# A change to a kernel

A Trainium2 kernel in Tile. Each change is traced through the code before it is run; then its result is given, and at the end why.

## The inputs

From the reference program:

~~~python
D_MODEL = 1024
BATCH = 1
SEQ = 512
DEPTH = 2
GRID_W = 64
CTX_LEN = 256
NA_HEADS = 8
HEAD_DIM = 64
NA_WIDTH = NA_HEADS * HEAD_DIM
WIN_H = 8
WIN_W = 16
SG_GROUPS = 4
SG_CHUNK = 128
SG_WIDTH = 512
D_FF = 2816
ROPE_THETA = 10000.0
EPS = 1e-6
N_MOD = 9
Q0, K0, V0 = 0, NA_WIDTH, 2 * NA_WIDTH
U0 = 3 * NA_WIDTH
VS0 = U0 + SG_WIDTH
G0 = VS0 + SG_WIDTH
IN_COLS = G0 + 2 * D_MODEL
kernel_name = "hybrid_na_gmlp_macaron_dit"
_drawn_inputs = setup_inputs
def setup_inputs(seed: int = 0) -> dict:
    key = jax.random.key(seed)
    ks = jax.random.split(key, 24)
    f32 = jnp.float32
    nrm = lambda k, shape, s: jax.random.normal(k, shape, f32) * s
    D, L = D_MODEL, DEPTH
    return {
        "x": nrm(ks[0], (BATCH, SEQ, D), 1.0),
        "c": nrm(ks[1], (BATCH, D), 1.0),
        "ctx": nrm(ks[2], (BATCH, CTX_LEN, D), 1.0),
        "c_ctx": nrm(ks[3], (D,), 1.0),
        "w_ada": nrm(ks[4], (L, D, N_MOD * D), 0.5 * D ** -0.5),
        "b_ada": nrm(ks[5], (L, N_MOD * D), 0.02),
        "norm_g": 1.0 + nrm(ks[6], (L, 3, D), 0.02),
        "w_ff1_up": nrm(ks[7], (L, D, 2 * D_FF), D ** -0.5),
        "w_ff1_down": nrm(ks[8], (L, D_FF, D), D_FF ** -0.5),
        "w_in": nrm(ks[9], (L, D, IN_COLS), D ** -0.5),
        "b_gate": nrm(ks[10], (L, 2 * D), 0.02),
        "rpb": nrm(ks[11], (L, NA_HEADS, 2 * WIN_H - 1, 2 * WIN_W - 1), 0.1),
        "ln_v_g": 1.0 + nrm(ks[12], (L, SG_WIDTH), 0.02),
        "ln_v_b": nrm(ks[13], (L, SG_WIDTH), 0.02),
        "w_s": nrm(ks[14], (L, SG_GROUPS, SG_CHUNK, SG_CHUNK), 0.5 * SG_CHUNK ** -0.5),
        "b_s": 1.0 + nrm(ks[15], (L, SG_GROUPS, SG_CHUNK), 0.02),
        "w_pa": nrm(ks[16], (L, NA_WIDTH, D), NA_WIDTH ** -0.5),
        "w_pb": nrm(ks[17], (L, SG_WIDTH, D), SG_WIDTH ** -0.5),
        "w_o": nrm(ks[18], (L, D, D), D ** -0.5),
        "w_ff2_up": nrm(ks[19], (L, D, 2 * D_FF), D ** -0.5),
        "w_ff2_down": nrm(ks[20], (L, D_FF, D), D_FF ** -0.5),
        "final_g": 1.0 + nrm(ks[21], (D,), 0.02),
    }
def setup_inputs(seed=0):
    import zlib
    import numpy as np
    out = dict(_drawn_inputs(seed))
    spreads = {}
    factors = {'ctx': 2.846,
     'norm_g': 7.295,
     'b_gate': 8.0,
     'rpb': 34.573,
     'ln_v_g': 31.945,
     'ln_v_b': 29.703,
     'b_s': 8.0,
     'final_g': 7.608}
    for name, (base, spread) in spreads.items():
        noise = np.random.default_rng([zlib.crc32(name.encode()), seed]).standard_normal(out[name].shape)
        drawn = base * np.exp(spread * noise) if base else spread * noise
        out[name] = __import__('jax').numpy.asarray(drawn.astype(out[name].dtype))
    for name, factor in factors.items():
        out[name] = (out[name] * factor).astype(out[name].dtype)
    return out
~~~

## The kernel

This version passes the check below. Parts that the changes do not touch are left out, as marked.

~~~python
import numpy as np
import concourse.bacc as bacc
import concourse.bass as bass
import concourse.tile as tile
from concourse import mybir
from concourse.bass_utils import run_bass_kernel_spmd
F32 = mybir.dt.float32
F32R = mybir.dt.float32r
AF = mybir.ActivationFunctionType
ALU = mybir.AluOpType
P = 128
D = 1024
KD = D // P
DEPTH = 2
NX = 512
NC = 256
T = NX + NC
GRID_W = 64
ROWS = NX // GRID_W
# ... lines 20 to 27 left out
LAST = (19, 3)
O_LAST = 3
MASKED = -1e30
BIG = 3e38
# ... lines 32 to 56 stand in the diff
BOTH = (CTX, LAT)
C_ADA = 0
C_NORM = DEPTH * N_MOD * KD
C_GATE = C_NORM + DEPTH * 3 * KD
C_FIN = C_GATE + DEPTH * 16
C_LNG = C_FIN + KD
# ... lines 63 to 66 left out
def token_order():
    t2 = np.arange(NX)
# ... lines 69 to 74 left out
def rope_tables():
    lat, _, _ = token_order()
    n_freq = HD // 4
    freqs = (np.float32(10000.0) ** (-np.arange(n_freq, dtype=np.float32) / np.float32(n_freq))).astype(np.float32)
    rows = (lat // GRID_W).astype(np.float32)
    cols = (lat % GRID_W).astype(np.float32)
    ang = np.concatenate([rows[None, :] * freqs[:, None], cols[None, :] * freqs[:, None]], 0).astype(np.float32)
    a64 = ang.astype(np.float64)
    return np.stack(
        [np.tile(np.cos(a64).astype(np.float32), (4, 1)), np.tile(np.sin(a64).astype(np.float32), (4, 1))], 1
    )
def bias_layout(rpb):
# ... lines 87 to 93 left out
    out = np.empty((HEADS, P, 3, 256), np.float32)
    for k, ok in enumerate(kinds):
        g = rpb[:, dr, np.clip(dc, 0, 2 * WIN_W - 2)]
        g = np.where(ok[None], g, np.float32(MASKED))
# ... lines 98 to 109 left out
def layout(inp):
# ... lines 111 to 119 left out
    d["first"] = a["w_ada"][0][:, :2 * D].reshape(KD, P, 2, KD, P).transpose(3, 1, 0, 2, 4).reshape(KD, P, 2048)
    cols = [
# ... lines 122 to 124 left out
    d["cols"] = np.concatenate(cols, 0).T
# ... lines 126 to 152 left out
    d["ol"] = np.concatenate(ol, 0)
    d["bt"] = np.concatenate([bias_layout(a["rpb"][l]) for l in range(DEPTH)], 0)
    ws = a["w_s"][:, :, chunk][:, :, :, chunk]
    d["ws"] = ws.transpose(0, 3, 1, 2).reshape(DEPTH, P, 512)
# ... lines 157 to 166 stand in the diff
    __slots__ = ("src", "n", "split", "raw", "hi", "lo")
    def __init__(self, src, n, split=True):
        self.src, self.n, self.split = src, n, split
        self.raw = self.hi = self.lo = None
# ... lines 171 to 183 stand in the diff
            moved = False
            if self.ready < self.loaded:
                u = self.units[self.ready]
                if not u.split:
                    self.ready += 1
                    moved = True
                elif self.hi_live < self.n_hi and most > 0:
                    most -= 1
# ... lines 192 to 198 stand in the diff
                    self.raw_live -= 1
                    self.ready += 1
                    moved = True
            if self.loaded < len(self.units) and self.raw_live < self.room:
                u = self.units[self.loaded]
                u.raw = pool.tile([P, 1024], F32, tag="wraw", bufs=self.n_raw, name="wraw")
                nc.sync.dma_start(out=u.raw[:, :u.n], in_=u.src[:, :u.n])
                self.raw_live += 1
                self.loaded += 1
                moved = True
            if not moved:
                return
    def take(self, units):
# ... lines 212 to 214 left out
        self.advance(max(0, self.used - self.ready))
        assert self.ready >= self.used, "weights not resident"
    def drop(self, units):
        for u in units:
            if u.split:
                self.hi_live -= 1
            else:
                self.raw_live -= 1
        self.advance(0)
class Core:
    def __init__(self, nc, tc, pools, A):
        self.nc, self.tc, self.A = nc, tc, A
        self.const, self.wts, self.big, self.tmp, self.psum, self.dram = pools
# ... lines 228 to 234 left out
        self.hold = False
    def t3(self, name, dt=F32):
        return self.big.tile([P, T], dt, tag="t3", bufs=self.n_t3, name=name)
    def ps(self, name="ps"):
        return self.psum.tile([P, 512], F32, tag="ps", bufs=8, name=name)
    def sm(self, n, name, bufs=4):
        return self.tmp.tile([P, n], F32, tag=name, bufs=bufs, name=name)
    def task(self, units, gen, own=False):
        self.tasks.append((units, gen, own))
    def background(self, gen):
        self.side.append(gen)
    def step(self):
        for side in (self.side2, self.side, self.side3):
            if side:
                try:
                    next(side[0])
# ... lines 251 to 255 left out
    def run(self):
        units = [u for us, _, _ in self.tasks for u in us]
        self.stream = Stream(self.nc, self.wts, units, self.n_raw, self.n_hi)
        for us, gen, own in self.tasks:
            if own:
                us = []
# ... lines 262 to 273 stand in the diff
        nc = self.nc
        wh, wl = w
        xh, xl = xs
        for g, (o, n) in enumerate(groups):
            nc.tensor.matmul(out[g][:, :n], lhsT=wh, rhs=xh[:, o:o + n], start=first, stop=False)
            nc.tensor.matmul(out[g][:, :n], lhsT=wh, rhs=xl[:, o:o + n], start=False, stop=False)
        for g, (o, n) in enumerate(groups):
            nc.tensor.matmul(out[g][:, :n], lhsT=wl, rhs=xh[:, o:o + n], start=False, stop=last)
    def block(self, out, groups, unit, ks, xs, every=4):
        n = len(ks)
        for i in range(n):
            w = (unit.hi[:, ks[i]:ks[i] + P], unit.lo[:, ks[i]:ks[i] + P])
            self.mm3(out, groups, w, xs[i], i == 0, i == n - 1)
            if (i + 1) % every == 0 and i + 1 < n:
                yield
    def setup(self):
# ... lines 290 to 298 stand in the diff
        nc.vector.memset(self.ones, 1.0)
        self.silu_c = const.tile([P, 16], F32, name="silu_c")
        nc.scalar.activation(out=self.silu_c, in_=self.cond, func=AF.Silu)
        nc.scalar.activation(out=self.sm(16, "nw")[:, :1], in_=self.ones[:, :1], func=AF.Sqrt)
        self.cond32 = self.t3("cond32")[:, :256]
# ... lines 304 to 307 left out
        self.scale1 = const.tile([P, KD], F32, name="scale1")
        nc.vector.tensor_scalar(
            out=self.scale1, in0=self.cols[:, C_ADA + KD:C_ADA + 2 * KD], scalar1=1.0, scalar2=None, op0=ALU.add
        )
        self.x = []
        for d in range(KD):
            x = self.t3("x")
            nc.sync.dma_start(out=x, in_=A["xt"][d])
            self.x.append(x)
        self.mods = [const.tile([P, N_MOD, 2, KD], F32, name=f"mods{l}") for l in range(DEPTH)]
        self.xs = self.dram.tile([KD, P, T], F32, name="xs")
        self.half_gate = const.tile([P, DEPTH * 16], F32, name="half_gate")
    def setup_late(self):
        nc = self.nc
        nc.vector.tensor_scalar(
            out=self.half_gate, in0=self.cols[:, C_GATE:C_GATE + DEPTH * 16], scalar1=0.5, scalar2=None, op0=ALU.mult
        )
    def large(self):
        return [self.const.tile([P, 1024], F32, tag=f"large{i}", name=f"large{i}") for i in range(3)]
    def tables(self):
        nc = self.nc
        *self.bt, self.rope = self.large()
        nc.sync.dma_start(out=self.rope, in_=self.A["rope"])
        for bt in self.bt:
            nc.gpsimd.memset(bt[:, 768:], 0.0)
    def conditions(self):
        nc = self.nc
        *self.condb, self.products = self.large()
        for c in range(2):
            nc.sync.dma_start(out=self.condb[c], in_=self.A["condb"][c])
# ... lines 338 to 340 left out
    def ada_units(self, l, idx):
        nc = self.nc
        m = self.mods[l][:, idx]
        def part(d, unit):
            for c, out in enumerate((self.products, unit.raw)):
                if c:
                    yield
                nc.vector.tensor_tensor_reduce(
                    out=out, in0=unit.raw, in1=self.condb[c], scale=1.0, scalar=0.0, op0=ALU.mult, op1=ALU.add,
                    accum_out=m[:, c, d:d + 1],
                )
            self.stream.drop([unit])
# ... lines 353 to 357 left out
        def start(d, unit):
            self.stream.take([unit])
            self.side3.append(part(d, unit))
        def post():
            b = self.cols[:, C_ADA + (l * N_MOD + idx) * KD:][:, :KD]
            for c in range(2):
                nc.vector.tensor_tensor(out=m[:, c], in0=m[:, c], in1=b, op=ALU.add)
            if idx % 3 == 1:
                g = self.cols[:, C_NORM + (l * 3 + idx // 3) * KD:][:, :KD]
                for c in range(2):
                    nc.vector.scalar_tensor_tensor(
                        out=m[:, c], in0=m[:, c], scalar=1.0, in1=g, op0=ALU.add, op1=ALU.mult
                    )
            if idx % 3 == 2:
                nc.vector.tensor_scalar(out=m, in0=m, scalar1=0.5, scalar2=None, op0=ALU.mult)
        units = [Unit(self.A["ada"][(l * N_MOD + idx - 2) * KD + d], 1024, split=False) for d in range(KD)]
        return [((l, idx), ([u], lambda d=d, u=u: start(d, u), True)) for d, u in enumerate(units)]
    def extras(self, n):
        self.owed += n
        while self.owed >= 1:
            self.owed -= 1
            if self.extra:
                self.task(*self.extra.pop(0)[1])
    def require(self, l, idx):
        while self.extra and self.extra[0][0] <= (l, idx):
            self.task(*self.extra.pop(0)[1])
# ... lines 384 to 386 left out
        self.task([], rest)
    def mod(self, l, idx, d, grp):
        assert (l, idx) in self.made, (l, idx)
        return self.mods[l][:, idx, int(grp[0] >= NX), d:d + 1]
    def square(self, box, d, grp, eng=None, merge=True):
        o, n = grp
        sq = self.t3("sq")[:, :n]
        x = self.x[d][:, o:o + n]
        if eng is None:
            self.nc.scalar.activation(out=sq, in_=x, func=AF.Square)
# ... lines 397 to 403 stand in the diff
    def rowsum(self, box, grp):
        n = grp[1]
        ps = self.ps("ss")
        tiles = box.pop(("sq", grp))
        for i, sq in enumerate(tiles):
            j = i % 4
            self.nc.tensor.matmul(
                ps[32 * j:32 * j + 32, :n], lhsT=self.ones[:, :32], rhs=sq, start=i < 4, stop=i + 4 >= len(tiles),
                skip_group_check=True, tile_position=(0, 32 * j),
            )
        return ps
    def rstd(self, box, grp, waits=(1, 1, 1), keep=False):
        nc = self.nc
        o, n = grp
        m = n // P
        for _ in range(waits[0]):
            yield None
        ss = self.rowsum(box, grp)
        rows = self.t3("rows")[:, :n]
        nc.scalar.copy(out=rows, in_=ss[:, :n])
        for _ in range(waits[1]):
            yield None
        ps = self.ps("st")
        for c in range(m):
            nc.tensor.matmul(ps[:, c:c + 1], lhsT=rows[:, c * P:(c + 1) * P], rhs=self.sel2[:, :1], start=True, stop=True)
        w = self.sm(16, "nw")
        v, r, q = w[:, :m], w[:, 4:4 + m], w[:, 8:8 + m]
        nc.vector.tensor_scalar(out=v, in0=ps[:, :m], scalar1=1.0 / D, scalar2=EPS, op0=ALU.mult, op1=ALU.add)
        nc.scalar.activation(out=r, in_=v, func=AF.Sqrt)
        nc.vector.reciprocal(out=r, in_=r)
        nc.vector.tensor_tensor(out=q, in0=r, in1=r, op=ALU.mult)
        nc.vector.tensor_tensor(out=q, in0=q, in1=v, op=ALU.mult)
        nc.vector.tensor_scalar(out=q, in0=q, scalar1=-0.5, scalar2=1.5, op0=ALU.mult, op1=ALU.add)
        nc.vector.tensor_tensor(out=r, in0=r, in1=q, op=ALU.mult)
        for _ in range(waits[2]):
            yield None
        pr = self.ps("rs")
        for c in range(m):
            nc.tensor.matmul(
                pr[:, c * P:(c + 1) * P], lhsT=r[:, c:c + 1].to_broadcast([P, P]), rhs=self.eye, start=True, stop=True
            )
        pr = pr[:, :n]
        if keep:
            rk = self.t3("rk")[:, :n]
            nc.scalar.copy(out=rk, in_=pr)
            pr = rk
        yield pr
    def norm(self, l, i, box, h, grp, waits=(1, 1, 1), keep=False):
        nc = self.nc
        o, n = grp
        for r in self.rstd(box, grp, waits, keep):
            yield
        hh, hl = h
        us = [None] * KD
        lag = 0 if keep else 1
        for d in range(KD + lag):
            if d < KD:
                us[d] = self.t3("nu")[:, :n]
                nc.vector.scalar_tensor_tensor(
                    out=us[d], in0=self.x[d][:, o:o + n], scalar=self.mod(l, 3 * i + 1, d, grp), in1=r, op0=ALU.mult,
                    op1=ALU.mult,
                )
                nc.scalar.activation(out=hh[d][:, o:o + n], in_=us[d], func=AF.Identity, bias=self.mod(l, 3 * i, d, grp))
            if keep:
# ... lines 468 to 474 stand in the diff
                us[e] = None
            if d == HOLD_END:
                self.hold = False
            yield
    def new_h(self):
        return [self.t3("hh", F32R) for _ in range(KD)], [self.t3("hl", F32R) for _ in range(KD)]
    def split(self, name, src, grps):
        nc = self.nc
        hi = self.t3(name + "h", F32R)
        lo = self.t3(name + "l", F32R)
# ... lines 485 to 490 left out
    def residual(self, l, idx, d, grp, ps):
        o, n = grp
        self.nc.vector.scalar_tensor_tensor(
            out=self.x[d][:, o:o + n], in0=ps[:, :n], scalar=self.mod(l, idx, d, grp), in1=self.x[d][:, o:o + n],
            op0=ALU.mult, op1=ALU.add,
        )
    def close(self, l, idx, units, xs, groups, box, after):
# ... lines 498 to 504 stand in the diff
                for d in range(KD):
                    ps = self.ps()
                    for k in range(ks):
                        i, c = divmod(d * ks + k, KD)
                        u = units[i]
                        if gi == 0 and u in left:
                            left.remove(u)
                            self.stream.take([u])
                        w = (u.hi[:, c * P:(c + 1) * P], u.lo[:, c * P:(c + 1) * P])
                        self.mm3([ps], [grp], w, xs[k](), k == 0, k == ks - 1)
                        if gi == len(groups) - 1 and c == KD - 1:
                            self.stream.drop([u])
                    self.residual(l, idx, d, grp, ps)
                    self.square(box, d, grp)
                    if gi == len(groups) - 1 and d >= HOLD:
                        self.hold = True
                    yield 2
            after(len(groups) - 1)
        self.task(units, gen, own=True)
    def opening(self, blocks, groups, h, done):
        def gen():
            out = [{} for _ in blocks]
            left = list(blocks)
            for gi, grp in enumerate(groups):
                self.drain_to(1 - gi)
# ... lines 530 to 537 stand in the diff
                        left.remove(u)
                        self.stream.take([u])
                    self.mm3([out[bi][grp]], [grp], (u.hi[:, k * P:(k + 1) * P], u.lo[:, k * P:(k + 1) * P]),
                             (h()[0][k], h()[1][k]), k == 0, k == KD - 1)
# ... lines 542 to 548 stand in the diff
        while len(self.side) > n:
            self.step()
    def ffn(self, l, f, groups, hbox, xgroups, box, after, start=False):
        A = self.A
        base = l * 2 + f
        idx = 6 * f + 2
        ups = [[Unit(A["up"][(base * NF + j) * 2 + s], 1024) for s in range(2)] for j in range(NF)]
        g = {}
        def act(j, out, grps):
            nc = self.nc
            s = self.t3("s")
            for gi, (o, n) in enumerate(grps):
                nc.scalar.activation(out=s[:, o:o + n], in_=out[0][gi][:, :n], func=AF.Silu)
                nc.vector.tensor_tensor(out=s[:, o:o + n], in0=s[:, o:o + n], in1=out[1][gi][:, :n], op=ALU.mult)
            g[j] = self.split("g", s, groups)
        outs = [[] for _ in range(NF)]
        def up(j):
            out = outs[j]
            def gen(u):
                ps = [self.ps() for _ in groups]
                yield from self.block(ps, groups, u, [k * P for k in range(KD)], list(zip(*hbox["h"])), UP_EVERY)
                out.append(ps)
                if len(out) == 2:
                    act(j, out, groups)
                yield
            for u in ups[j][1:] if j == 1 else ups[j]:
                self.task([u], lambda u=u: gen(u))
                self.extras(START_EXTRAS if start and j < 6 else EXTRAS[base])
        def first():
            def done(out):
                act(0, out[:2], groups)
                outs[1].append(out[2])
            self.opening(ups[0] + ups[1][:1], xgroups, lambda: hbox["h"], done)
        def begin():
# ... lines 583 to 585 left out
            def load(d):
                held[d] = [self.t3("ch") for _ in range(3)]
                for i, t in enumerate(held[d]):
                    n = min(KD - 3 * i, 3) * 256
                    nc.sync.dma_start(out=t[:, :n], in_=A["first"][d][:, 768 * i:768 * i + n])
            def raw(d):
                ch = held.pop(d)
                ps = self.ps("ada")
                for k in range(KD):
                    j = k % 4
                    nc.tensor.matmul(
                        ps[32 * j:32 * j + 32, :256], lhsT=self.cond32[:, 32 * k:32 * k + 32],
                        rhs=ch[k // 3][:, (k % 3) * 256:(k % 3) * 256 + 256], start=k < 4, stop=k >= 4,
                        skip_group_check=True, tile_position=(0, 32 * j),
                    )
                t = self.t3("adc")[:, :256]
                nc.scalar.copy(out=t, in_=ps[:, :256])
                held[d] = ps, t
            def fin(d):
                ps, t = held.pop(d)
                for i in range(2):
                    nc.tensor.matmul(
                        ps[:, 256 + 2 * i:258 + 2 * i], lhsT=t[:, i * P:(i + 1) * P], rhs=self.sel2, start=True, stop=True
                    )
                nc.vector.tensor_scalar(
                    out=self.mods[0][:, 0, :, d], in0=ps[:, 256:258], scalar1=self.cols[:, C_ADA + d:C_ADA + d + 1],
                    scalar2=None, op0=ALU.add,
                )
                nc.vector.tensor_scalar(
                    out=self.mods[0][:, 1, :, d], in0=ps[:, 258:260], scalar1=self.scale1[:, d:d + 1],
                    scalar2=self.cols[:, C_NORM + d:C_NORM + d + 1], op0=ALU.add, op1=ALU.mult,
                )
# ... lines 618 to 627 stand in the diff
                        self.square(box, d, grp, nc.vector if grp == CTX else None, False)
                hbox["h"] = self.new_h()
                norms = [self.norm(0, 0, box, hbox["h"], grp, (0, 1, 1), True) for grp in groups]
# ... lines 631 to 647 stand in the diff
                out = [[self.ps() for _ in groups] for _ in blocks]
                hh, hl = hbox["h"]
                load(3)
                for k in range(KD):
                    for i, (u, ps) in enumerate(zip(blocks, out)):
                        w = (u.hi[:, k * P:(k + 1) * P], u.lo[:, k * P:(k + 1) * P])
                        self.mm3(ps, groups, w, (hh[k], hl[k]), k == 0, k == KD - 1)
                        if i == 0 and k + 1 < KD:
                            fin(k + 1)
                            step()
                            step()
                    if k + 2 < KD:
                        raw(k + 2)
# ... lines 661 to 669 stand in the diff
                self.cond32 = None
                self.setup_late()
                self.conditions()
                self.silu_conditions()
            self.task(blocks, gen, own=True)
        def down(p):
# ... lines 676 to 678 left out
            for d in range(KD):
                u = Unit(A[f"dm{p}"][base * KD + d], m * P)
                def gen(d=d, u=u):
                    ps = [self.ps() for _ in groups]
                    yield from self.block(ps, groups, u, [k * P for k in range(m)], [g[f0 + k] for k in range(m)], DOWN_EVERY)
                    for gi, grp in enumerate(groups):
                        self.residual(l, idx, d, grp, ps[gi])
                    yield
                self.task([u], gen)
                if p < len(MAINS) - 1 or d < QUIET:
                    self.extras(EXTRAS[base] * DOWN_SHARE)
        if not start and self.extra:
            self.task([], lambda: self.conditions())
        j = 0
        for p, (f0, m) in enumerate(MAINS):
            while j <= f0 + m if p < len(MAINS) - 1 else j < NF:
                up(j) if j else begin() if start else first()
                if j == 0 and not start and self.extra:
                    self.task([], lambda: self.silu_conditions())
                j += 1
            down(p)
        self.require(*((l, 7) if f == 0 else (l + 1, 1)))
        units = [Unit(A["dl"][base * LAST[1] + k], 1024) for k in range(LAST[1])]
# ... lines 702 to 719 stand in the diff
        qgroups = groups if l == 0 else (LAT,)
        wide = T if l == 0 else NX
        win = A["win"][36 * l:36 * l + 36]
        unit = lambda i: Unit(win[i], 1024)
# ... lines 724 to 729 left out
        def rope(kind, g, out, grps):
            even, odd = out
            cos, sin = self.rope[:, :NX], self.rope[:, NX:]
            re, ro = self.t3("re"), self.t3("ro")
            cut = ROT * ROWS
            parts = ((0, NX, 0),) if kind == "k" else ((cut, NX - cut, 0), (0, cut, NX - cut))
            scale = HD ** -0.5 if kind == "q" else 1.0
            if len(grps) > 1:
                nc.scalar.activation(out=re[:, NX:], in_=even[1][:, :NC], func=AF.Copy, scale=scale)
                nc.scalar.activation(out=ro[:, NX:], in_=odd[1][:, :NC], func=AF.Copy, scale=scale)
            for dst, x0, x1, op in ((re, cos, sin, ALU.subtract), (ro, sin, cos, ALU.add)):
                for o, n, to in parts:
                    nc.vector.scalar_tensor_tensor(
                        out=dst[:, to:to + n], in0=even[0][:, o:o + n], scalar=scale, in1=x0[:, o:o + n], op0=ALU.mult,
                        op1=ALU.mult,
                    )
                yield
                b = self.t3("rb")[:, :NX]
                nc.vector.scalar_tensor_tensor(
                    out=b, in0=odd[0][:, :NX], scalar=scale, in1=x1, op0=ALU.mult, op1=ALU.mult
# ... lines 750 to 755 left out
            st["qk"][kind, g] = (re, ro)
        early = {}
        def qk(kind, g):
            us = [unit((0 if kind == "q" else 4) + 2 * g + s) for s in range(2)]
            grps = qgroups if kind == "q" else groups
            def gen():
                out = early.pop((kind, g), [])[:]
                for u in us[len(out):]:
                    ps = [self.ps() for _ in grps]
                    yield from self.block(ps, grps, u, ks, list(zip(*h())), EVERY[l])
                    out.append(ps)
# ... lines 767 to 779 stand in the diff
                u = us[k // 4]
                o = (k % 4) * 256
                wh, wl = u.hi[:, o:o + 256], u.lo[:, o:o + 256]
                for i, (t, w) in enumerate(((hh, wh), (hh, wl), (hl, wh))):
# ... lines 784 to 786 left out
        def values(g):
            us = [unit(8 + 2 * g + s) for s in range(2)]
            def gen():
                v = st["v"][g] = [self.t3("v", F32R) for _ in range(4)]
                for tc in range(T // P):
                    ps = self.ps()
                    by_token(us, lambda t: t[:, tc * P:(tc + 1) * P], ps, 0)
# ... lines 794 to 803 left out
            self.task(us, gen)
        def restack(head):
            g, hh = divmod(head, 4)
            out = []
            for kind, n in (("q", wide), ("k", T)):
                t = self.t3("rs")
                for i, src in enumerate(st["qk"][kind, g] * 2):
# ... lines 811 to 813 left out
            nc.sync.dma_start(out=bt[:, :768], in_=A["bt"][l * HEADS + head])
            return out
        def stacks(raw):
            q, k = raw
            qs, ka, kb = self.t3("qs", F32R), self.t3("ka", F32R), self.t3("kb", F32R)
# ... lines 819 to 823 left out
            nc.scalar.copy(out=ka, in_=k)
            nc.gpsimd.tensor_tensor(out=kb, in0=k, in1=ka.bitcast(F32), op=ALU.subtract)
            yield qs, ka, kb
        def keys(t, i):
            if i == 3:
                return t[:, :NX].rearrange("p (a b) -> p a b", b=P)[:, 0::3]
            return t[:, i * P:(i + 2) * P]
        def scores(item):
            head, lat, i = item["id"]
            qs, ka, kb = item["stack"]
            bt = self.bt[head % 2]
            ps = self.ps("sc")
# ... lines 836 to 845 stand in the diff
                q = qs[:, NX + i * P:NX + (i + 1) * P]
                n = 256
                for j, t in enumerate((ka, kb)):
                    nc.tensor.matmul(ps[:, :256], lhsT=q, rhs=t[:, NX:], start=j == 0, stop=j == 1)
                bias = bt[:, 768:].rearrange("p (a b) -> p a b", b=256)
            sp = self.tmp.tile([P, 512], F32, tag="sp", bufs=4, name="sp")
            w = self.sm(4, "sw", 6)
# ... lines 853 to 862 left out
        def shares(item):
            sp, n, w = item["p"], item["n"], item["w"]
            nc.vector.reciprocal(out=w[:, 2:3], in_=w[:, 1:2])
            nc.vector.tensor_scalar(out=sp[:, :n], in0=sp[:, :n], scalar1=w[:, 2:3], scalar2=None, op0=ALU.mult)
        def turn(item):
            sp, n = item["p"], item["n"]
            ps = self.ps("pt")
            for j in range(n // P):
                nc.tensor.transpose(ps[:, j * P:(j + 1) * P], sp[:, j * P:(j + 1) * P], self.eye)
# ... lines 872 to 880 left out
        def weighted(item):
# ... lines 882 to 888 left out
            for j, c in enumerate(chunks):
# ... lines 890 to 894 left out
            key = 2 * g + hh // 2
            if key not in st["oa"]:
                st["oa"][key] = self.t3("oa")
            oa = st["oa"][key]
# ... lines 899 to 902 left out
            if not lat:
                parts = ((0, P, NX + i * P),)
            elif i == 3:
                parts = ((0, cut, NX - cut), (cut, P - cut, 0))
# ... lines 907 to 912 left out
        def attention():
# ... lines 914 to 922 left out
            next(make)
            for _ in range(FIRST[1]):
                yield
            nxt = next(make)
# ... lines 927 to 976 left out
        def u_block(f):
            un = unit(12 + f)
            def gen():
# ... lines 980 to 991 left out
        def vs_half(half):
            us = [unit(16 + 2 * half + s) for s in range(2)]
            def gen():
# ... lines 995 to 1031 left out
        def gating():
# ... lines 1033 to 1063 left out
            nc.vector.tensor_tensor(out=r, in0=r, in1=q, op=ALU.mult)
            yield
            held = None
            for n in range(n_ch + 1):
                pair = None
                if n < n_ch:
                    t = self.t3("vn")
                    for half in range(2):
                        nc.vector.tensor_scalar(
                            out=t[:, 256 * half:256 * half + 256], in0=part(n, half), scalar1=ag[:, n, 0:1],
                            scalar2=r[:, n:n + 1], op0=ALU.subtract, op1=ALU.mult,
# ... lines 1075 to 1082 left out
        def gates(d):
            for s, un in enumerate((unit(20 + d), unit(28 + d))):
                def gen(s=s, un=un):
                    ps = [self.ps() for _ in qgroups]
                    yield from self.block(ps, qgroups, un, ks, list(zip(*h())), EVERY[l])
# ... lines 1088 to 1092 left out
                    t = self.t3("ga")
                    b = self.half_gate[:, l * 16 + 8 * s + d:][:, :1]
                    for gi, (o, n) in enumerate(qgroups):
                        nc.scalar.activation(out=t[:, o:o + n], in_=ps[gi][:, :n], func=AF.Tanh, bias=b, scale=0.5)
                    st["g", s, d] = t
                    yield
                self.task([un], gen)
# ... lines 1100 to 1102 left out
        def merge(d):
            un = Unit(A["pab"][l * KD + d], 1024)
            def gen():
                m = st["g", 0, d]
                for s in range(2):
                    ps = [self.ps() for _ in qgroups]
                    yield from self.block(ps, qgroups, un, ks[4 * s:4 * s + 4], st["ab"][4 * s:4 * s + 4], 2)
                    t = st.pop(("g", s, d))
                    for gi, (o, n) in enumerate(qgroups):
                        nc.vector.scalar_tensor_tensor(
                            out=t[:, o:o + n], in0=t[:, o:o + n], scalar=1.0, in1=ps[gi][:, :n], op0=ALU.add, op1=ALU.mult
# ... lines 1114 to 1118 left out
            self.task([un], gen)
        def project(d):
            un = Unit(A["om"][l * KD + d], (KD - O_LAST) * P)
            def gen():
                if d == 0:
                    self.x = [None] * KD
                for e in ([0, 1] if d == 0 else [d + 1] if d + 1 < KD else []):
                    self.x[e] = self.t3("x")
                    nc.gpsimd.dma_start(out=self.x[e][:, :wide], in_=self.xs[e][:, :wide])
                ps = [self.ps() for _ in qgroups]
                n = KD - O_LAST
                yield from self.block(ps, qgroups, un, ks[:n], [st["m"][k] for k in range(n)], 2)
                for gi, grp in enumerate(qgroups):
                    self.residual(l, 5, d, grp, ps[gi])
                yield
            self.task([un], gen)
        self.task([], lambda: self.tables())
        qk("k", 0)
        qk("q", 0)
        self.task([], lambda: spill())
        self.task([], lambda: gating_loads())
        values(0)
        self.task([], lambda: self.background(attention()))
# ... lines 1142 to 1144 left out
        self.task([], lambda: gating_setup())
# ... lines 1146 to 1149 left out
        self.task([], lambda: self.background(gating()))
        for d in range(KD):
            gates(d)
        self.task([], lambda: join())
        for d in range(KD):
            merge(d)
        for d in range(KD):
            project(d)
# ... lines 1158 to 1164 stand in the diff
            es.enter_context(tc.tile_pool(name="const", bufs=1)),
            es.enter_context(tc.tile_pool(name="wts", bufs=1)),
            es.enter_context(tc.tile_pool(name="big", bufs=1)),
            es.enter_context(tc.tile_pool(name="tmp", bufs=1)),
            es.enter_context(tc.tile_pool(name="psum", bufs=8, space=bass.MemoryType.PSUM)),
            es.enter_context(tc.tile_pool(name="dram", bufs=1, space=bass.MemoryType.DRAM)),
        ]
        core = Core(nc, tc, pools, A)
        core.n_t3 = 38
        core.n_raw, core.n_hi = 4, 4
        hbox, box = {}, {}
        with tc.manual_schedule():
            core.setup()
            core.extra = [s for l in range(DEPTH) for i in range(2 if l == 0 else 0, N_MOD) for s in core.ada_units(l, i)]
            def then(l, i, groups):
                def after(gi):
                    if gi == 0:
                        hbox["h"] = core.new_h()
                    core.background(core.norm(l, i, box, hbox["h"], groups[gi], WAITS[gi]))
                return after
            both = BOTH
            for l in range(DEPTH):
# ... lines 1187 to 1195 stand in the diff
    A = {n: nc.dram_tensor(n, a.shape, F32, kind="ExternalInput").ap() for n, a in d.items()}
    A["out"] = nc.dram_tensor("out", (KD, P, NX), F32, kind="ExternalOutput").ap()
    with tile.TileContext(nc) as tc:
        program(nc, tc, A)
    return run_bass_kernel_spmd(nc, [d], core_ids=[0]).results[0]["out"]
def kernel(**inputs):
    lat, _, _ = token_order()
    got = np.asarray(launch(layout(inputs))).reshape(D, NX)
    out = np.empty((1, NX, D), np.float32)
    out[0, lat] = got.T
    return out
~~~

## The check

Each version is built for the chip and then run in the instruction-level simulator with its race detector on. The run must end, and the outputs must be finite and agree with the reference within bounds. A version can fail by a data race, a semaphore race, a deadlock, NaN or inf, wrong values, a read of memory that it has not written, or a refusal by the build. The simulator fills memory that was never written with NaN and refuses most reads of bytes that still belong to an earlier tile. Tile gives a tile its slot at its first write; tiles of one tag take their slots in the order in which the code first writes them, while other ready work may be reordered; a deadlock over slots is found when the kernel is built. The race detector takes semaphore waits and drains, with what follows from them, as order. Queue order serves between TensorE's matmuls and transposes, except in the row-tile case below; on another engine it does not order a compute instruction's write after an earlier compute instruction's read, whatever the distance. It also counts as data races, when nothing orders them, two engines on one PSUM bank and 32-partition quadrant, reads included; two matmuls from different row tiles of one tiling mode into one bank and quadrant; and two Pool instructions in which different Q7 cores both read or both write the same 16 partitions, the cores being counted from each operand's start partition. A wait on an engine's compute instruction covers its earlier compute instructions. Most reads of SBUF or PSUM bytes last written under another tensor's name are refused, padding included.

## Change 1, to the kernel above

~~~diff
--- before.py
+++ after.py
@@ -32,25 +32,20 @@
 ROT = 8
 EVERY = (2, 3)
 LAG_T = 2
-LEAD = 2
-STEP_FIRST = 1
+LEAD = 3
 FIRST = (2, 1, 2)
 UP_EVERY = 2
 DOWN_EVERY = 2
-EXTRAS = (0.85, 0.7, 0.7, 0)
+EXTRAS = (0.88, 0.7, 0.8, 0)
 QUIET = 5
 START_EXTRAS = 1.05
 HOLD = 5
 WAITS_END = (1, 2, 3)
-BUSY = (1, 0, 1, 0)
-ROOM = (1, 2)
+AT_END = 5
 HOLD_END = 4
-POOL_LO = 2
 DOWN_SHARE = 0.5
-THIRD = (("q", 0), 0)
-POOL_HL = 0
 LAG_W = 4
-WAITS = ((1, 2, 3), (2, 2, 2))
+WAITS = ((1, 2, 3), (3, 2, 2))
 CTX = (NX, NC)
 HALVES = ((0, 256), (256, 256))
 LAT = (0, NX)
@@ -157,10 +152,9 @@
     row = lambda v: np.broadcast_to(v.reshape(DEPTH, 1, 512), (DEPTH, P, 512))
     d["bs"] = row(a["b_s"][:, :, chunk])
     d["rope"] = rope_tables().reshape(P, 1024)
-    pick = np.zeros((P, 10), np.float32)
-    for j in range(4):
-        for c in range(2):
-            pick[32 * j + c, 2 * j + c] = pick[32 * j + 2 + c, 2 * j + c] = pick[32 * j + c, 8 + c] = 1
+    pick = np.zeros((P, 2), np.float32)
+    for c in range(2):
+        pick[c::32, c] = 1
     d["eye"] = np.concatenate([np.eye(P, dtype=np.float32), pick], 1)
     return {k: np.ascontiguousarray(v) for k, v in d.items()}
 class Unit:
@@ -171,13 +165,9 @@
 class Stream:
     def __init__(self, nc, pool, units, n_raw, n_hi):
         self.nc, self.pool, self.units = nc, pool, units
-        self.n_raw, self.n_hi, self.room = n_raw, n_hi, n_raw
+        self.n_raw, self.n_hi, self.room = n_raw, n_hi, n_raw - 1
         self.loaded = self.ready = self.used = 0
-        self.raw_live = self.hi_live = self.splits = 0
-        self.busy = False
-    def pool_lo(self, u):
-        self.splits += 1
-        return self.busy or (POOL_LO and self.splits % POOL_LO == 0)
+        self.raw_live = self.hi_live = 0
     def advance(self, most=1):
         nc, pool = self.nc, self.pool
         while True:
@@ -192,7 +182,7 @@
                     u.hi = pool.tile([P, 1024], F32R, tag="whi", bufs=self.n_hi, name="whi")
                     u.lo = pool.tile([P, 1024], F32R, tag="wlo", bufs=self.n_hi, name="wlo")
                     nc.scalar.copy(out=u.hi[:, :u.n], in_=u.raw[:, :u.n])
-                    (nc.gpsimd if self.pool_lo(u) else nc.vector).tensor_tensor(
+                    nc.gpsimd.tensor_tensor(
                         out=u.lo[:, :u.n], in0=u.raw[:, :u.n], in1=u.hi[:, :u.n].bitcast(F32), op=ALU.subtract
                     )
                     self.hi_live += 1
@@ -262,12 +252,9 @@
             else:
                 self.stream.take(us)
             for n in gen() or ():
-                if not STEP_FIRST:
-                    self.stream.advance()
                 for _ in range(1 if n is None else n):
                     self.step()
-                if STEP_FIRST:
-                    self.stream.advance(0 if self.hold else 1)
+                self.stream.advance(0 if self.hold else 1)
             self.stream.drop(us)
         self.drain()
     def mm3(self, out, groups, w, xs, first, last):
@@ -290,9 +277,9 @@
         nc, A, const = self.nc, self.A, self.const
         self.cond = const.tile([P, 16], F32, name="cond")
         nc.scalar.dma_start(out=self.cond, in_=A["cond"].rearrange("p k c -> p (k c)"))
-        eye = const.tile([P, P + 10], F32, name="eye")
+        eye = const.tile([P, P + 2], F32, name="eye")
         nc.scalar.dma_start(out=eye, in_=A["eye"])
-        self.eye, self.sel8, self.sel2 = eye[:, :P], eye[:, P:P + 8], eye[:, P + 8:]
+        self.eye, self.sel2 = eye[:, :P], eye[:, P:]
         self.cols = const.tile([P, C_ALL], F32, name="cols")
         nc.scalar.dma_start(out=self.cols, in_=A["cols"])
         self.ones = const.tile([P, P], F32, name="ones")
@@ -397,7 +384,7 @@
         else:
             eng.tensor_tensor(out=sq, in0=x, in1=x, op=ALU.mult)
         sums = box.setdefault(("sq", grp), [])
-        if not merge or d in (0, 3, 5, 7):
+        if not merge or d in (0, 3, 6, 7):
             sums.append(sq)
         else:
             self.nc.gpsimd.tensor_tensor(out=sums[-1], in0=sums[-1], in1=sq, op=ALU.add)
@@ -468,7 +455,7 @@
                 yield
             if d >= lag:
                 e = d - lag
-                (nc.gpsimd if POOL_HL == 2 or POOL_HL == 1 and n == 256 else nc.vector).scalar_tensor_tensor(
+                nc.vector.scalar_tensor_tensor(
                     out=hl[e][:, o:o + n], in0=us[e], scalar=self.mod(l, 3 * i, e, grp),
                     in1=hh[e][:, o:o + n].bitcast(F32), op0=ALU.add, op1=ALU.subtract,
                 )
@@ -498,7 +485,7 @@
         ks = len(xs)
         def gen():
             left = list(units)
-            self.stream.busy = True
+            self.nc.scalar.activation(out=self.sm(16, "nw")[:, :1], in_=self.ones[:, :1], func=AF.Sqrt)
             for gi, grp in enumerate(groups):
                 if gi:
                     after(gi - 1)
@@ -530,8 +517,7 @@
                 for o in out:
                     o[grp] = o[groups[0]][:, grp[0]:] if gi and groups == HALVES else self.ps()
                 pairs = [(bi, k) for bi in range(len(blocks)) for k in range(KD)]
-                if gi:
-                    pairs.sort(key=lambda p: p[1])
+                pairs.sort(key=(lambda p: p[1]) if gi else (lambda p: (p[0] > 1, p[1])))
                 for i, (bi, k) in enumerate(pairs):
                     u = blocks[bi]
                     if u in left:
@@ -542,7 +528,6 @@
                     if i % 2 == 1:
                         yield
             self.stream.drop(blocks)
-            self.stream.busy = False
             done([[o[g] for g in ((groups[0],) if groups == HALVES else sorted(groups))] for o in out])
         self.task(blocks, gen, own=True)
     def drain_to(self, n):
@@ -618,10 +603,10 @@
             def gen():
                 stream = self.stream
                 load(0)
-                stream.room = ROOM[0]
+                stream.room = 1
                 stream.advance(0)
                 load(1)
-                stream.room = ROOM[1]
+                stream.room = 2
                 stream.advance(0)
                 for d in range(KD):
                     for grp in groups:
@@ -631,17 +616,14 @@
                 step = lambda: [next(n) for n in norms]
                 step()
                 step()
-                stream.busy = BUSY[0]
                 stream.advance(1)
                 raw(0)
-                stream.busy = BUSY[1]
                 stream.advance(1)
                 step()
                 fin(0)
                 step()
                 step()
                 load(2)
-                stream.busy = BUSY[2]
                 raw(1)
                 stream.advance(1)
                 stream.take(blocks)
@@ -661,9 +643,8 @@
                     if k + 4 < KD:
                         load(k + 4)
                     elif k + 4 == KD:
-                        stream.room += 1
+                        stream.room = stream.n_raw - 1
                     yield 0
-                stream.busy = False
                 stream.drop(blocks)
                 act(0, out[:2], groups)
                 outs[1].append(out[2])
@@ -702,18 +683,49 @@
         self.close(l, idx, units, [lambda k=k: g[LAST[0] + k] for k in range(LAST[1])], xgroups, box, after)
     def finish(self, groups, box):
         nc = self.nc
-        def steps(grp):
+        first = {}
+        gain = lambda d: self.cols[:, C_FIN + d:C_FIN + d + 1]
+        def slot(d, grp):
+            i = d % 3
+            if i == 0:
+                first["t"] = self.t3("out")
+            return first["t"][:, 256 * i:256 * i + 256]
+        def out(d, grp):
             o, n = grp
-            for r in self.rstd(box, grp, WAITS_END):
-                yield
+            m = d % 3 + 1
+            if m == 3 or d == KD - 1:
+                nc.sync.dma_start(
+                    out=self.A["out"][d + 1 - m:d + 1, :, o:o + n].rearrange("k p t -> p k t"),
+                    in_=first["t"][:, :m * 256].rearrange("p (k t) -> p k t", t=256),
+                )
+        def scaled(d, grp, r):
+            o, n = grp
+            nc.vector.scalar_tensor_tensor(
+                out=slot(d, grp), in0=self.x[d][:, o:o + n], scalar=gain(d), in1=r, op0=ALU.mult, op1=ALU.mult
+            )
+            out(d, grp)
+        def steps(gi):
+            grp = o, n = groups[gi]
+            if gi == 0:
+                for r in self.rstd(box, grp, WAITS_END, True):
+                    yield
+                first["r"] = r
+                return
+            gen = self.rstd(box, grp, (1, 1, 1))
+            next(gen)
+            yield
+            next(gen)
+            for d in range(AT_END):
+                scaled(d, groups[0], first["r"])
+            yield
+            next(gen)
+            for d in range(AT_END, KD):
+                scaled(d, groups[0], first["r"])
+            yield
+            r = next(gen)
             for d in range(KD):
-                g = self.cols[:, C_FIN + d:C_FIN + d + 1]
-                nc.vector.scalar_tensor_tensor(
-                    out=self.x[d][:, o:o + n], in0=self.x[d][:, o:o + n], scalar=g, in1=r, op0=ALU.mult, op1=ALU.mult
-                )
-                nc.sync.dma_start(out=self.A["out"][d][:, o:o + n], in_=self.x[d][:, o:o + n])
-                yield
-        return lambda gi: self.background(steps(groups[gi]))
+                scaled(d, grp, r)
+        return lambda gi: self.background(steps(gi))
     def mixing(self, l, hbox, hgroups, xgroups, box, after):
         nc, A = self.nc, self.A
         groups = (LAT, CTX)
@@ -767,13 +779,13 @@
                     yield
                 self.side2.append(rope(kind, g, out, grps))
             if (kind, g) == ("k", 0):
-                third = unit(THIRD[1])
+                third = unit(0)
                 def done(out):
-                    early[THIRD[0]] = [out[2][:len(qgroups)]] if THIRD[0][0] == "q" else [out[2]]
+                    early["q", 0] = [out[2][:len(qgroups)]]
                     self.side2.append(rope(kind, g, out[:2], grps))
                 self.opening(us + [third], hgroups, h, done)
             else:
-                self.task(us[1:] if (kind, g) == THIRD[0] else us, gen)
+                self.task(us[1:] if (kind, g) == ("q", 0) else us, gen)
         def by_token(us, c, ps, at):
             hh, hl = h()
             for k in range(KD):
@@ -836,10 +848,10 @@
             if lat:
                 q = qs[:, i * P:(i + 1) * P]
                 n = 512
-                for j, t in enumerate((ka, kb)):
-                    nc.tensor.matmul(ps[:, :256], lhsT=q, rhs=keys(t, i), start=j == 0, stop=j == 1)
-                for j, t in enumerate((ka, kb)):
-                    nc.tensor.matmul(ps[:, 256:], lhsT=q, rhs=t[:, NX:], start=j == 0, stop=j == 1)
+                nc.tensor.matmul(ps[:, :256], lhsT=q, rhs=keys(ka, i), start=True, stop=False, skip_group_check=True)
+                nc.tensor.matmul(ps[:, 256:], lhsT=q, rhs=ka[:, NX:], start=False, stop=False, skip_group_check=True)
+                nc.tensor.matmul(ps[:, :256], lhsT=q[:64], rhs=keys(kb, i)[:64], start=False, stop=False, skip_group_check=True, tile_position=(0, 0))
+                nc.tensor.matmul(ps[:, 256:], lhsT=q[64:], rhs=kb[64:, NX:], start=False, stop=True, skip_group_check=True, tile_position=(64, 0))
                 kind = (1, 0, 0, 2)[i]
                 bias = bt[:, kind * 256:].rearrange("p (a b) -> p a b", b=256)[:, 0::3 - kind]
             else:
@@ -1158,7 +1170,7 @@
         us = [Unit(A["ol"][l * O_LAST + k], 1024) for k in range(O_LAST)]
         n = KD - O_LAST
         self.close(l, 5, us, [lambda k=k: st["m"][n + k] for k in range(O_LAST)], xgroups, box, after)
-def program(nc, tc, A):
+def program(nc, tc, A, stop=None, dbg=None):
     from contextlib import ExitStack
     with ExitStack() as es:
         pools = [
@@ -1187,9 +1199,16 @@
                 grps = (LAT, CTX) if l == 0 else (LAT,)
                 xgrps = both if l == 0 else HALVES
                 core.ffn(l, 0, (LAT, CTX), hbox, both, box, then(l, 1, both), start=l == 0)
+                if stop == "mix" and l == 0: break
                 core.mixing(l, hbox, both, xgrps, box, then(l, 2, xgrps))
+                if stop == "ffn2" and l == 0: break
                 after = then(1, 0, both) if l == 0 else core.finish(xgrps, box)
                 core.ffn(l, 1, grps, hbox, xgrps, box, after)
+                if stop == "l1" and l == 0: break
+            def dump():
+                for d in range(KD):
+                    nc.sync.dma_start(out=A["dbg"][d], in_=core.x[d])
+            if stop: core.task([], lambda: dump())
             core.run()
 def launch(d):
     nc = bacc.Bacc("TRN2", target_bir_lowering=False, num_devices=1)
~~~

### Trace

1. Hunks in order.
 - Constants: LEAD 2→3, EXTRAS, WAITS; AT_END is new; STEP_FIRST, BUSY, ROOM, POOL_LO, THIRD and POOL_HL go.
 - Layout: `pick` becomes [128,2], so "eye" is [128,130].
 - Stream: room becomes n_raw-1, `pool_lo` and `busy` go, and `u.lo` (tag wlo) is always written by gpsimd.
 - Run loop: step, then advance. Setup: eye tile P+2, `sel8` gone.
 - square: merge points (0,3,6,7). norm: `hl` on vector.
 - close: a scalar Sqrt into an "nw" tile. opening: new sort for gi=0. begin: literal rooms.
 - finish: rewritten with t3 "out" tiles and grouped DMAs.
 - mixing: THIRD replaced by literals.
 - scores: latent matmuls rearranged in one "ps" bank, with row tiles.
 - program: stop/dbg arguments.

2. Removed names. Is any still read? `pool_lo`, `busy`, BUSY, ROOM, THIRD, STEP_FIRST and POOL_HL have their printed uses removed in the same diff. `sel8` has no printed reader; `rstd` and `fin` use `self.sel2`. The left-out lines cannot be checked for them.

3. `pick[c::32, c] = 1` sets rows c, 32+c, 64+c, 96+c in column c. The old columns 8 and 9 had `pick[32*j+c, 8+c] = 1`, which are the same rows. The tile is P+2 wide and `eye[:, P:]` is two columns wide, so DMA and shapes agree.

4. Stream room. `begin` sets 1, then 2, then `stream.n_raw - 1` = 3; the old path was 1, 2, 2+1 = 3. The values match. `u.lo` on gpsimd reads `u.raw` and `u.hi` in SBUF, legal for Pool; all operands start at partition 0, so each Q7 core keeps its own 16 partitions.

5. square with d in (0,3,6,7): sums are {0,1,2}, {3,4,5}, {6}, {7}, four tiles. `rowsum` gives j=0..3, each with start true (i<4) and stop true (i+4>=4). Every quadrant is written, so the `rows` copy reads written PSUM. Those tiles use `(0, 32*j)`: one row group, four column groups, different quadrants.

6. close: the Sqrt writes `self.sm(16,"nw")[:, :1]` from `ones`, written in setup. Nobody reads the result; the slot is released and recycled among 4. It has the same form as the line in `setup`.

7. opening at gi=0: the sort key gives (0,0),(1,0),(0,1),(1,1),…,(1,7), then block 2. Takes come as block 0, block 1, block 2, in unit order. Could a matmul read an `hh[k]` not yet issued? `self.drain_to(1 - gi)` leaves at most one side generator at gi=0, so the first group's norm has been traced to its end. Each block has its own bank here, so interleaving does not clear another group's bits.

8. finish. gi=0: `rstd(..., True)` copies to `rk`, kept in `first["r"]`. gi=1 runs behind it in `self.side`. With waits (1,1,1) its yields are None, None, None, pr, matching the four `next(gen)` calls. Slots: d=0,1,2 fill one tile and send at d=2 with m=3 to out[0:3]; d=3,4 come before the yield, d=5 sends out[3:6]; d=6,7 send at d=7 with m=2 to out[6:8]. Each sent 256-column slice was written. The second half then starts a new tile at d=0. Rearranged shapes are [128,m,256] on both sides. All 16 pieces are sent once.

9. norm's `hl` on vector: us, hh and hl are SBUF, and the scalar is a [P,1] slice of mods; it was a vector line already under POOL_HL = 0. `stop` is None at the only call, so `dump` and the breaks are never taken.

10. LEAD = 3 is consumed in left-out attention lines; whether it presses on `sp` (bufs 4) or the eight banks cannot be told.

11. scores, latent branch. `ps = self.ps("sc")` is [128,512] fp32, exactly one 2 KiB bank. First matmul: ka into columns 0-255, start=True, clears the bank's bits and sets its own columns. Second: ka into 256-511, start=False; those bits are clear, so it overwrites. So far the bits work, and both have K=128, ordered by the queue.

12. Third: `lhsT=q[:64]`, `keys(kb, i)[:64]`, output `ps[:, :256]`, `tile_position=(0, 0)`. q is [64,128], so the output has M=128: partitions 0-127, all four quadrants. Bits are set, so it accumulates. Fourth: `lhsT=q[64:]`, `kb[64:, NX:]`, output `ps[:, 256:]`, `tile_position=(64, 0)`: again all four quadrants of the same bank. Both are 64-row by 128-column tiles: one tiling mode, row tiles 0 and 64.

13. Does anything order the third and fourth? They are neighbours on TensorE with disjoint columns, with no printed wait, other engine's result or bank change between them. The Trainium skill, on PSUM, says different row tiles cannot access one bank at the same time and that software must synchronise them; it measured error 1004 for two TensorE writes from different row tiles into one bank × quadrant. Disjoint columns do not help, the unit being bank × quadrant. Tile gives two TensorE instructions queue order only, which is not enough across row tiles. In TensorE terms the row groups differ, so the two can run concurrently, with starts about 4 ns apart. Queue order therefore closes nothing.

14. Operand legality: start partitions 0 and 64 agree with the tile positions, and the K extents match on both sides. No build refusal shows. The first item reaches this with every latent score, on all heads of both layers.

15. Values: the third matmul uses rows 0-63 and the fourth rows 64-127 of `qs`. `restack` repeats sources (`* 2`), so the halves may carry a high and a low part of q; how `qs` is filled is left out. If so, the context columns get low×low instead of high×low, a small finite error. It ranks below the race.

16. Weighing: rewrites in finish, opening, square and layout close. The row-tiled pair in `scores` puts two row tiles of one mode into one bank and quadrants with nothing between them, for every latent item. That does not depend on the schedule. The forecast is a data race on the PSUM bank; a deadlock from the unseen LEAD lines is only possible.

Verdict before the run: it fails with a data race (chance of passing: 4 in 100).

### Result

The version failed with a data race.

~~~text
PsumBankConflict: PSUM bank conflict (core 0): PE WRITE(sc_5505) and the earlier PE WRITE(sc_5505) both use PSUM bank 3, partitions 0-31, and nothing orders them: the earlier instruction is PE instruction #3707 and engine PE is only synchronized with PE instructions through #3632. PSUM collision: two Tensor Engine matmuls from different row tiles (stationary operands at SBUF partitions 0 and 64, tiling mode 64x128) write the same PSUM bank quadrant (partitions 0-127 and 0-127) without ordering. The PE array runs different row tiles of one tiling mode concurrently; on trn2 this is NRT error 1004 (PSUM_COLLISION) at 4 or more fp32 columns per matmul and silently wrong sums at 1-2 columns.
Prior Instruction I-5508 :  PE Matmult wait:S[Pool_49]>=107 out=[dt.float32@sc_5505_set:[[512, 128], [1, 256]]] in=[dt.float32r@kb_5462_set:[[768, 64], [1, 256]], dt.float32r@qs_5460_set:[[768, 64], [1, 128]]] start_tensor_calc=False stop_tensor_calc=False tile_size=(64, 128) tile_position=(0, 0) 
Current Instruction I-5509 :  PE Matmult out=[dt.float32@sc_5505_set+256:[[512, 128], [1, 256]]] in=[dt.float32r@kb_5462_set+49664:[[768, 64], [1, 256]], dt.float32r@qs_5460_set+49152:[[768, 64], [1, 128]]] start_tensor_calc=False stop_tensor_calc=True tile_size=(64, 128) tile_position=(64, 0)  update:S[PE_49]+=76
~~~

## Trying a fix

Steps 12 and 13 found it: I-5508 (`q[:64]`, `tile_position=(0, 0)`) and I-5509 (`q[64:]`, `(64, 0)`) write sc_5505 in bank 3. Full-height `kb` matmuls supply one row tile, hence queue order, in one bank; they also remove step 15's uncertainty about which half of `qs` is used.

~~~diff
--- before.py
+++ after.py
@@ -851,6 +851,6 @@
                 nc.tensor.matmul(ps[:, :256], lhsT=q, rhs=keys(ka, i), start=True, stop=False, skip_group_check=True)
                 nc.tensor.matmul(ps[:, 256:], lhsT=q, rhs=ka[:, NX:], start=False, stop=False, skip_group_check=True)
-                nc.tensor.matmul(ps[:, :256], lhsT=q[:64], rhs=keys(kb, i)[:64], start=False, stop=False, skip_group_check=True, tile_position=(0, 0))
-                nc.tensor.matmul(ps[:, 256:], lhsT=q[64:], rhs=kb[64:, NX:], start=False, stop=True, skip_group_check=True, tile_position=(64, 0))
+                nc.tensor.matmul(ps[:, :256], lhsT=q, rhs=keys(kb, i), start=False, stop=True, skip_group_check=True)
+                nc.tensor.matmul(ps[:, 256:], lhsT=q, rhs=kb[:, NX:], start=False, stop=True, skip_group_check=True)
                 kind = (1, 0, 0, 2)[i]
                 bias = bt[:, kind * 256:].rearrange("p (a b) -> p a b", b=256)[:, 0::3 - kind]
~~~

All four latent matmuls now use the full array, so queue order serves. The first clears the bank's bits, the second overwrites columns 256-511, and the `kb` pair accumulates, giving the sums of the kernel before the change. No tile or slot is added. The remaining risk is a later fault that the early stop hid, in the rewritten `finish` or in left-out lines that use LEAD; the printed parts show none, so passing is likely. Chance of passing: 80 in 100.

The patched version passed the check.

The run confirms that the race is gone and that no later part of this version fails the check; the patched version was not run on a chip. The patch cures the fault. It gives up the two half-height `kb` matmuls and their possible overlap, and keeps the single `start=True` and the rest of the change. Returning only one of the two lines to full height was not tested alone.

## Why change 1 failed

The rule stands on the Trainium skill's PSUM page and in the message: matmuls from different row tiles of one tiling mode may not write one bank and quadrant without ordering, and queue order does not cover them. Before the change, every latent score matmul used the full array with `lhsT=q`, so queue order sufficed.

The fault is real on the chip as well: the same page measured error 1004 for such writes at 4 or more fp32 columns, and each here has 256.

The trace in hindsight. Step 13 decided it: neighbours on TensorE, one bank, row tiles 0 and 64, nothing between. Steps 11 and 12 supplied the bank and the four quadrants, which the message confirms.

Steps 2, 10 and 15 rested partly on left-out lines; step 15's low×low reading is a guess about how `qs` is filled. The patched version does not have that suspected fault, since it multiplies all 128 rows of `qs` with `kb`. It keeps LEAD = 3 and the new `finish`, `opening` and `square`, so the doubt in step 10 about slots and banks is settled for the build and the simulator.

To carry over. When matmuls of one tiling mode lie in different row tiles, check whether their outputs share a PSUM bank and quadrant: disjoint columns and TensorE queue order do not make that safe. Separate banks, or an order between the two writes beyond the queue's, do.
